# A change to a kernel

A Trainium2 kernel in Tile. Each change is traced through the code before it is run; then its result is given, and at the end why.

## The inputs

From the reference program:

~~~python
D_MODEL = 1024
BATCH = 1
SEQ = 1024
DEPTH = 1
N_META = 16
CONV_K = 4
RMS_EPS = 1e-6
L2_EPS = 1e-6
D_FF = 4 * D_MODEL
N_BRANCH = 3
GDN_HEADS = 8
GDN_DK = 128
GDN_DV = 128
GDN_CHUNK = 64
GDN_QK_W = GDN_HEADS * GDN_DK
GDN_V_W = GDN_HEADS * GDN_DV
SSD_HEADS = 16
SSD_HEAD_DIM = 64
SSD_INNER = SSD_HEADS * SSD_HEAD_DIM
SSD_GROUPS = 4
SSD_HPG = SSD_HEADS // SSD_GROUPS
SSD_STATE = 128
SSD_CHUNK = 128
SSD_CONV_DIM = SSD_INNER + 2 * SSD_GROUPS * SSD_STATE
SWA_Q_HEADS = 16
SWA_KV_HEADS = 4
SWA_REP = SWA_Q_HEADS // SWA_KV_HEADS
SWA_HEAD_DIM = 64
SWA_WINDOW = 128
SWA_Q_W = SWA_Q_HEADS * SWA_HEAD_DIM
SWA_KV_W = SWA_KV_HEADS * SWA_HEAD_DIM
IN_SIZES = (GDN_QK_W, GDN_QK_W, GDN_V_W, GDN_V_W, GDN_HEADS, GDN_HEADS,
            SSD_INNER, SSD_CONV_DIM, SSD_HEADS,
            SWA_Q_W, SWA_KV_W, SWA_KV_W,
            N_BRANCH * D_MODEL)
IN_W = sum(IN_SIZES)
kernel_name = "hybrid_gdn_ssd_swa_sink_block"
_first_inputs = setup_inputs
~~~

The reference program's inputs, by name, type and shape:

~~~text
x: float32 [1, 1024, 1024]
meta_tokens: float32 [16, 1024]
norm1_w: float32 [1, 1024]
w_in: float32 [1, 1024, 11808]
gdn_conv_w: float32 [1, 4, 3072]
gdn_a_log: float32 [1, 8]
gdn_dt_bias: float32 [1, 8]
gdn_norm_w: float32 [1, 128]
ssd_conv_w: float32 [1, 4, 2048]
ssd_conv_b: float32 [1, 2048]
ssd_dt_bias: float32 [1, 16]
ssd_a_log: float32 [1, 16]
ssd_d: float32 [1, 16]
ssd_norm_w: float32 [1, 1024]
swa_sinks: float32 [1, 16]
w_proj_gdn: float32 [1, 1024, 1024]
w_proj_ssd: float32 [1, 1024, 1024]
w_proj_swa: float32 [1, 1024, 1024]
w_out: float32 [1, 1024, 1024]
norm2_w: float32 [1, 1024]
w_up: float32 [1, 1024, 4096]
w_down: float32 [1, 4096, 1024]
final_norm_w: float32 [1024]
~~~

## The kernel

This version passes the check below. Parts that the changes do not touch are left out, as marked.

~~~python
from contextlib import ExitStack
import concourse.bass as bass
import concourse.tile as tile
from concourse import mybir
from concourse.masks import make_identity
F32 = mybir.dt.float32
F32R = mybir.dt.float32r
U32 = mybir.dt.uint32
AF = mybir.ActivationFunctionType
ALU = mybir.AluOpType
AX = mybir.AxisListType
PSUM = bass.MemoryType.PSUM
DRAM = bass.MemoryType.DRAM
P = 128
D = 1024
KT = D // P
SEQ = 1024
META = 16
T = SEQ + META
NB = SEQ // P
NC = NB + 1
GH = 8
SH = 16
SG = 4
NFF = 32
L2E = 1e-6
RMSE = 1e-6
CH_ALL = ((0, 348), (348, 346), (694, 346))
HALVES = ((0, 528), (528, T))
CH_REAL = ((META, 512), (META + 512, 512))
C_CONVG = 0
C_CONVS = C_CONVG + 96
C_CONVB = C_CONVS + 64
C_N1 = C_CONVB + 16
C_N2 = C_N1 + 8
C_GNW = C_N2 + 8
C_SNW = C_GNW + 1
C_DSK = C_SNW + 8
NCOL = C_DSK + 8
W_G = 0
W_S = 32
W_A = 56
W_M = 68
KW = SEQ + 4 * META
NM = 17
NPR = NFF // 2
HOIST = 2
WL, WR, WY, WS = 1800, 3200, 2000, 2200
def cs(c):
    return 0 if c == 0 else META + (c - 1) * P
class Trunk:
    def __init__(self, ctx, tc, I, out):
        self.ctx, self.tc, self.nc, self.I, self.out = ctx, tc, tc.nc, I, out
        nc = self.nc
        self.const = ctx.enter_context(tc.tile_pool(name="const", bufs=1))
        self.wst = ctx.enter_context(tc.tile_pool(name="wst", bufs=2))
        self.dram = ctx.enter_context(tc.tile_pool(name="scr", bufs=1, space=DRAM))
        self.pmm = ctx.enter_context(tc.tile_pool(name="pmm", bufs=3, space=PSUM))
        self.pcr = ctx.enter_context(tc.tile_pool(name="pcr", bufs=3, space=PSUM))
# ... lines 60 to 63 left out
        self.ident = const.tile([P, P], F32, name="ident")
        make_identity(nc, self.ident)
        self.tri = const.tile([P, P], F32, name="tri")
# ... lines 67 to 69 left out
        self.ones = const.tile([P, 1], F32, name="ones")
        nc.gpsimd.memset(self.ones, 1.0)
        self.pneg = const.tile([P, 16], F32, name="pneg")
        nc.gpsimd.memset(self.pneg, -0.5)
        self.ppos = const.tile([P, 16], F32, name="ppos")
        nc.gpsimd.memset(self.ppos, 0.5)
        self.cols = const.tile([P, NCOL], F32, name="cols")
        nc.scalar.dma_start(self.cols, I["cols"])
        self.hnw = const.tile([P, 9], F32, name="hnw")
        nc.vector.tensor_scalar(self.hnw, self.cols[:, C_GNW:C_GNW + 9], 0.5, None, op0=ALU.mult)
        self.hdk = const.tile([P, 8], F32, name="hdk")
        nc.vector.tensor_scalar(self.hdk, self.cols[:, C_DSK:C_DSK + 8], 0.5, None, op0=ALU.mult)
        self.sink = const.tile([P, SH], F32, name="sink")
        nc.scalar.dma_start(self.sink, I["sinks"].broadcast_to([P, SH]))
        self.yd = [self.dram.tile([KT, P, SEQ], F32, name=f"yd{b}") for b in range(3)]
        self.gad = self.dram.tile([3 * KT, P, SEQ], F32, name="gad")
        self.acd = self.dram.tile([NPR, 7, P, 512], F32, name="acd")
        self.hd = self.dram.tile([NB, P, D], F32, name="hd")
        self.rowd = self.dram.tile([32, NC, P], F32, name="rowd")
        self.ald = self.dram.tile([32, NC], F32, name="ald")
        self.frd = self.dram.tile([SG, NB, P], F32, name="frd")
    def open_psum(self):
        self.pbx.close()
        self.pbr = self.pbx.enter_context(self.tc.tile_pool(name="pbr", bufs=2, space=PSUM, reuse_waits="tile"))
    def pb(self, name):
        return self.pbr.tile([P, 512], F32, name=name, tag="pb", bufs=2)
    def pd(self, name):
        return self.pdr.tile([P, 512], F32, name=name, tag="pd", bufs=2)
    def pc(self, name):
        return self.pcr.tile([P, 512], F32, name=name, tag="pc", bufs=3)
    def split_w(self, src, name):
        nc = self.nc
        wr = self.wst.tile([P, KT, P], F32, name=name + "r", tag="wr")
        nc.sync.dma_start(wr.rearrange("p k c -> p (k c)"), src)
        wh = self.wst.tile([P, KT, P], F32R, name=name + "h", tag="wh")
        nc.scalar.activation(wh, wr, AF.Copy)
        wl = self.wst.tile([P, KT, P], F32R, name=name + "l", tag="wl")
        nc.gpsimd.tensor_tensor(wl, wr, wh.bitcast(F32), op=ALU.subtract)
        return wh, wl
    def half(self, tag, bufs, name, dt=F32R, pool=None):
        return (pool or self.lp).tile([P, 512], dt, name=name, tag=tag, bufs=bufs)
    def split_half(self, src, name, place, eng):
        nc = self.nc
        r = self.half("r", 4, name + "r", F32)
        nc.sync.dma_start(r, src)
        h, l = place(name + "h"), place(name + "l")
        nc.scalar.activation(h, r, AF.Copy)
        eng.tensor_tensor(l, r, h.bitcast(F32), op=ALU.subtract)
        return h, l
    def gemm(self, w, h, chunks, name, ptag="mm", bufs=3):
        nc = self.nc
        wh, wl = w
        hh, hl = h
        for c0, n in chunks:
            ps = self.pmm.tile([P, 512], F32, name=name, tag=ptag, bufs=3)
            seq = ((wh, hh), (wh, hl), (wl, hh))
            for i, (a, b) in enumerate(seq):
                for k in range(KT):
                    nc.tensor.matmul(ps[:, 0:n], a[:, k, :], b[k][:, c0:c0 + n],
# ... lines 129 to 131 left out
    def weave(self, steps):
        self.co, self.room = steps, 0
    def tick(self, n):
        if self.co is None:
            return
        self.room -= n
        if self.room <= 0:
            co, self.co = self.co, None
            w = next(co, None)
            if w is not None:
                self.co, self.room = co, w
    def drain(self):
        co, self.co = self.co, None
        if co is not None:
            for _ in co:
                pass
    def proj(self, t, chunks, name):
        w = self.split_w(self.I["win"][t], name)
        return self.gemm(w, (self.hnh, self.hnl), chunks, name)
    def stage_norm(self):
        nc, tc = self.nc, self.tc
        hnh = self.hn.tile([P, KT, T], F32R, name="hnh")
        hnl = self.hn.tile([P, KT, T], F32R, name="hnl")
# ... lines 155 to 157 left out
        n1b = xp.tile([P, D], F32, name="n1b", bufs=1)
        nc.scalar.dma_start(n1b, self.I["n1row"].broadcast_to([P, D]))
        ss = xp.tile([P, NC], F32, name="xss", bufs=1)
        nc.vector.memset(ss, 1.0)
        rs = xp.tile([P, NC], F32, name="xrs", bufs=1)
        xts = []
        for c in range(NC):
            n = META if c == 0 else P
            xt = xp.tile([P, D], F32, name="xt", bufs=NC)
# ... lines 167 to 169 left out
            sq = xp.tile([P, D], F32, name="xsq", bufs=1)
            nc.scalar.activation(sq[0:n], xt[0:n], AF.Square, accum_out=ss[0:n, c:c + 1])
        for c in range(NC):
# ... lines 173 to 179 left out
            xn = xp.tile([P, D], F32, name="xn", bufs=3)
# ... lines 181 to 195 left out
    def stage_small(self):
        nc, tc = self.nc, self.tc
        const = self.c2
        R = 32
        self.ngam = const.tile([P, NC, R], F32, name="ngam")
        self.eg = const.tile([P, NC, R], F32, name="eg")
        self.neg = const.tile([P, NC, GH], F32, name="neg")
        self.tail = const.tile([P, NC, R], F32, name="tail")
        self.egl = const.tile([P, R, NC], F32, name="egl")
        self.beta = const.tile([P, NC, GH], F32, name="beta")
        self.dt8 = const.tile([P, NC, SH], F32, name="dt8")
        sp = self.sp
        self.val = sp.tile([P, NC, R], F32, name="val")
        wr = sp.tile([P, KT, R], F32, name="wsr")
        nc.scalar.dma_start(wr.rearrange("p k c -> p (k c)"), self.I["wsm"])
        wh = sp.tile([P, KT, R], F32R, name="wsh")
        nc.vector.tensor_copy(wh, wr)
        wl = sp.tile([P, KT, R], F32R, name="wsl")
        nc.vector.tensor_tensor(wl, wr, wh.bitcast(F32), op=ALU.subtract)
        par = sp.tile([P, 3, R], F32, name="par")
        nc.scalar.dma_start(par.rearrange("p a r -> p (a r)"), self.I["par"].broadcast_to([P, 3 * R]))
        su = sp.tile([R, NC * P], F32, name="su", tag="su")
        for c0, n in CH_ALL:
            ps = self.pmm.tile([P, 512], F32, name="smm", tag="mm", bufs=3)
# ... lines 220 to 229 left out
        def t(name):
            return sp.tile(b3, F32, name=name)
# ... lines 232 to 243 left out
        s2 = t("s2")
        nc.vector.tensor_tensor(s2, s, s, op=ALU.mult)
# ... lines 246 to 253 left out
        fac = sp.tile([P, R], F32, name="fac")
# ... lines 255 to 266 left out
        rows = sp.tile([R, NC, P], F32, name="rows", tag="su")
        alr = sp.tile([R, NC], F32, name="alr")
# ... lines 269 to 281 left out
        alb = sp.tile([P, R, NC], F32, name="alb")
# ... lines 283 to 288 left out
    def bt(self, tag, name, shape=None):
        if tag in self.tags:
            return self.br.tile(shape or [P, T], F32, name=name, tag=tag, bufs=self.tags[tag])
        return self.bp.tile(shape or [P, T], F32, name=name, tag=tag, bufs=self.xtags[tag])
    def together(self, *gens):
        out = [None] * len(gens)
        live = list(range(len(gens)))
        while live:
            for i in list(live):
                try:
                    next(gens[i])
                except StopIteration as e:
                    out[i] = e.value
                    live.remove(i)
        return out
    def conv_silu(self, *args):
        return self.together(self.conv_steps(*args))[0]
    def conv_steps(self, wt, tag, wcol, bcol, name):
# ... lines 307 to 309 left out
        dst = self.bt(tag, name + "2")
        nc.gpsimd.memset(raw[:, 0:3], 0.0)
        for c0, n, ps in self.proj(wt, CH_ALL, name):
# ... lines 313 to 326 left out
        return dst
    def gate_silu(self, wt, dst, name):
        nc = self.nc
        for c0, n, ps in self.proj(wt, CH_REAL, name):
            th = self.bt("th", name + "th", [P, 528])[:, 0:512]
            nc.scalar.activation(th, ps, AF.Tanh, scale=0.5)
            nc.vector.scalar_tensor_tensor(dst[:, c0 - META:c0 - META + n], th, 1.0, ps,
                                           op0=ALU.add, op1=ALU.mult)
    def to_tok(self, src, name, nchunk=NC, pool=None):
        nc = self.nc
        for c0 in range(0, nchunk, 4):
            m = min(4, nchunk - c0)
            ps = (pool or self.pb)(name)
            for j in range(m):
                s = cs(c0 + j)
                nc.tensor.transpose(ps[:, j * P:(j + 1) * P], src[:, s:s + P], self.ident)
            yield c0, m, ps[:, 0:m * P].rearrange("p (c t) -> p c t", t=P)
    def rows_of(self, r, name):
        gm = self.bt("gm", name, [P, NC, P])
        self.nc.sync.dma_start(gm, self.rowd[r:r + 1].broadcast_to([P, NC, P]))
        return gm
    def gdn_in(self, h, i, tag, name):
        return self.conv_steps(W_G + 4 * h + i, tag, C_CONVG + 4 * (i * GH + h), None, name)
    def gdn_first(self):
        k2, v2 = self.together(self.gdn_in(0, 1, "k2", "k"), self.gdn_in(0, 2, "qv", "v"))
        return dict(h=0, k2=k2, v2=v2)
    def gdn_k(self, h):
        return dict(h=h, k2=self.together(self.gdn_in(h, 1, "k2", "k"))[0])
    def gdn_kr(self, st):
        nc, h, k2 = self.nc, st["h"], st["k2"]
        s = lambda nm, w=NC: self.sm.tile([P, w], F32, name=nm)
        pss = s("pss")
        kt = self.bt("kt", "kt", [P, NC, P])
        for c0, m, ps in self.to_tok(k2, "ktp"):
            nc.scalar.copy(kt[:, c0:c0 + m, :], ps)
            for c in range(c0, c0 + m):
                jk = self.sm.tile([P, P], F32, name="jk", bufs=1)
# ... lines 364 to 384 left out
        dm0 = self.sm.tile([32, 32], F32, name="dm0")
# ... lines 386 to 389 left out
        w0 = self.sm.tile([32, 32], F32, name="w0")
# ... lines 391 to 399 left out
        ps = self.pb("kk0")
# ... lines 401 to 404 left out
    def gdn_v(self, s):
        if "v2" not in s:
            s["v2"] = self.together(self.gdn_in(s["h"], 2, "qv", "v"))[0]
    def gdn_vr(self, s):
        nc, vsc, v2 = self.nc, s["vsc"], s["v2"]
        vt = self.bt("vt", "vt", [P, NC, P])
        for c0, m, ps in self.to_tok(v2, "vtp"):
            nc.vector.tensor_tensor(vt[:, c0:c0 + m, :], ps,
                                    vsc[:, c0:c0 + m].unsqueeze(2).broadcast_to([P, m, P]), op=ALU.mult)
        s["vt"] = vt
    def gdn_q(self, st):
        h = st["h"]
        st["q2"] = self.together(self.gdn_in(h, 0, "qv", "q"))[0]
    def gdn_qr(self, st):
        nc, q2, qt, k2, dm, bk = self.nc, st["q2"], st["qt"], st["k2"], st["dm"], st["bk"]
        s = lambda nm, w=NC: self.sm.tile([P, w], F32, name=nm)
# ... lines 421 to 432 left out
        for c0 in (1, 5):
# ... lines 434 to 437 left out
            for j in range(4):
                c = c0 + j
                jk = self.sm.tile([P, P], F32, name="jk", bufs=1)
# ... lines 441 to 444 left out
    def gdn_solve(self, s):
# ... lines 446 to 448 left out
        lbd = self.dram.tile([n_, 32, 32], F32, name="lbd", bufs=2)
        ubd = self.dram.tile([n_, 33, 32], F32, name="ubd", bufs=2)
# ... lines 451 to 469 left out
        tt = self.tt
        um = self.sm.tile([32, 32], F32, name="um")
# ... lines 472 to 480 left out
    def gdn_levels(self, s):
        nc = self.nc
        w, u, tt = s["w"], s["u"], self.tt
        def v(ps, lo, hi, t):
            return ps[lo:hi, 0:NB * t].rearrange("p (c t) -> p c t", t=t)
        q = self.bt("qs", "qs", [P, NB, 64])
        ps = self.pc("lq")
# ... lines 488 to 494 left out
        ps = self.pc("lu")
# ... lines 496 to 502 left out
        ps = self.pc("lt")
# ... lines 504 to 508 left out
        ps = self.pc("lq2")
# ... lines 510 to 515 left out
        ps = self.pc("lu2")
# ... lines 517 to 521 left out
    def gdn_scan(self, s):
        nc = self.nc
        h, vt, kt, u = s["h"], s["vt"], s["kt"], s["u"]
        S = None
        ms = self.sm.tile([P, NB], F32, name="ms")
        for c in range(NC):
# ... lines 528 to 531 left out
            else:
                ps = self.pc("ks")
                nc.tensor.matmul(ps[:, 0:P], s["k2"][:, cs(c):cs(c) + P], S, start=True, stop=True)
                rr = self.sm.tile([P, P], F32, name="rr")
# ... lines 536 to 542 left out
            y = self.sm.tile([P, P], F32, name="y")
# ... lines 544 to 546 left out
            if c < NC - 1:
                ps = self.pc("psn")
                nc.tensor.matmul(ps[:, 0:P], kt[0:n, c, :], y[0:n], start=True, stop=True)
                S2 = self.sm.tile([P, P], F32, name="S")
# ... lines 551 to 555 left out
                S = S2
            if c > 0:
# ... lines 558 to 561 left out
                sqo = self.sm.tile([P, P], F32, name="sqo", bufs=1)
# ... lines 563 to 565 left out
    def gdn_gate(self, s):
        s["g"] = self.bt("gt", "gt", [P, SEQ])
        self.gate_silu(W_G + 4 * s["h"] + 3, s["g"], "gg")
    def gdn_final(self, s):
        nc = self.nc
        h, vt, ms = s["h"], s["vt"], s["ms"]
        f0 = self.sm.tile([P, NB], F32, name="f0")
        nc.vector.scalar_tensor_tensor(f0, ms, 1.0 / P, s["qe"], op0=ALU.mult, op1=ALU.add)
        f = self.sm.tile([P, NB], F32, name="f")
# ... lines 575 to 608 left out
    def gdn_tail(self, s):
        yield from self.gdn_levels(s)
        yield from self.gdn_scan(s)
# ... lines 612 to 624 left out
    def ssd_b(self, st):
        g = st["g"]
        st["b2"] = self.conv_silu(W_S + 6 * g + 2, "qv", C_CONVS + 4 * (8 + g), C_CONVB + 8 + g, "b")
    def ssd_c(self, st):
        g = st["g"]
        st["c2"] = self.conv_silu(W_S + 6 * g + 3, "k2", C_CONVS + 4 * (12 + g), C_CONVB + 12 + g, "c")
    def ssd_bt(self, st):
        nc = self.nc
        btk = st["btk"] = self.bt("gm", "btk", [P, NC, P])
        for c0, m, ps in self.to_tok(st["b2"], "btp"):
            nc.scalar.copy(btk[:, c0:c0 + m, :], ps)
    def ssd_cb(self, st):
        nc, b2, c2 = self.nc, st["b2"], st["c2"]
        cb = st["cb"] = self.bt("qt", "cb", [P, NB, P])
        for c0 in (1, 5):
            ps = self.pb("cb")
            for j in range(4):
                a = cs(c0 + j)
                nc.tensor.matmul(ps[:, j * P:(j + 1) * P], b2[:, a:a + P], c2[:, a:a + P], start=True, stop=True)
            nc.scalar.copy(cb[:, c0 - 1:c0 + 3, :], ps.rearrange("p (c t) -> p c t", t=P))
    def ssd_x(self, st, t):
        g = st["g"]
        x2 = self.conv_silu(W_S + 6 * g + t, "kt", C_CONVS + 4 * (2 * g + t), C_CONVB + 2 * g + t, "x")
        st.setdefault("xs", []).append(x2)
# ... lines 649 to 652 left out
        for c0, m, ps in self.to_tok(st["xs"][t], "xtp"):
# ... lines 654 to 663 left out
    def ssd_z(self, st, t):
        z = self.bt("x4", "z", [P, SEQ])
        self.gate_silu(W_S + 6 * st["g"] + 4 + t, z, "z")
        st.setdefault("z", []).append(z)
# ... lines 668 to 704 left out
        nc, dms, xd, yt = self.nc, st["dms", t], st["xd"], st["yts"][t]
# ... lines 706 to 716 left out
    def ssd_feat(self, st, t):
        nc, g, x2, yt = self.nc, st["g"], st["xs"][t], st["yts"][t]
        for c0 in (1, 5):
            ps = self.pc("yfs")
            for j in range(4):
                nc.tensor.transpose(ps[:, j * P:(j + 1) * P], yt[:, c0 - 1 + j, :], self.ident)
            sl = x2[:, cs(c0):cs(c0) + 512]
            nc.vector.scalar_tensor_tensor(sl, sl, self.hdk[:, 2 * g + t:2 * g + t + 1], ps,
                                           op0=ALU.mult, op1=ALU.add)
        nc.gpsimd.tensor_tensor(x2[:, META:T], x2[:, META:T], st["z"][t], op=ALU.mult)
    def ssd_stats(self, st):
# ... lines 728 to 738 left out
        f1 = self.sm.tile([P, NB], F32, name="sf1")
        nc.vector.tensor_scalar(f1, sts[:, 0:NB], 1.0 / 1024.0, RMSE, op0=ALU.mult, op1=ALU.add)
        f = st["f"] = self.sm.tile([P, NB], F32, name="sf")
        nc.gpsimd.tensor_tensor(f, f1, self.pneg[:, 0:NB], op=ALU.pow)
    def ssd_row(self, st):
        nc, g = self.nc, st["g"]
        ps = self.pc("sfr")
        nc.tensor.transpose(ps[0:NB, 0:P], st["f"], self.ident)
        fr = self.sm.tile([NB, P], F32, name="sfr")
        nc.vector.tensor_copy(fr, ps[0:NB, 0:P])
        nc.sync.dma_start(self.frd[g], fr)
    def ssd_norm(self, st):
        nc, g = self.nc, st["g"]
        fb = self.bt("gt", "fb", [P, SEQ])
        nc.sync.dma_start(fb, self.frd[g].rearrange("c t -> (c t)").unsqueeze(0).broadcast_to([P, SEQ]))
        for t in range(2):
            x2 = st["xs"][t]
            nc.vector.scalar_tensor_tensor(x2[:, META:T], x2[:, META:T],
                                           self.hnw[:, 1 + 2 * g + t:2 + 2 * g + t], fb,
                                           op0=ALU.mult, op1=ALU.mult)
            nc.sync.dma_start(self.yd[1][2 * g + t], x2[:, META:T])
    def open_rest(self):
        self.px.close()
        self.px = ExitStack()
        self.bp = self.px.enter_context(self.tc.tile_pool(name="bp2", bufs=1, reuse_waits="tile"))
        nc = self.nc
        self.trim = self.bp.tile([P, P], U32, name="trim")
        trt = self.bt("hs", "trt", [P, P])
        nc.gpsimd.memset(trt, 1.0)
        nc.gpsimd.affine_select(out=trt, in_=trt, compare_op=ALU.is_ge, fill=0.0,
                                base=0, pattern=[[-1, P]], channel_multiplier=1)
        nc.vector.tensor_copy(self.trim, trt)
# ... lines 771 to 803 left out
    def swa_pair(self, pr, last):
# ... lines 805 to 807 left out
        for c0, n, ps in self.proj(wt, CH_ALL, "ak"):
            nc.scalar.copy(kf[:, c0:c0 + n], ps)
        ks = [self.br.tile([P, KW], F32R, name="ks0", tag="k2", bufs=self.tags["k2"]),
              self.br.tile([P, KW], F32R, name="ks1", tag="kt", bufs=self.tags["kt"])]
        kls = [self.br.tile([P, KW], F32R, name="kl0", tag="gm", bufs=self.tags["gm"]),
               self.br.tile([P, KW], F32R, name="kl1", tag="kt", bufs=self.tags["kt"])]
        def cat(t, rows):
            return [t[rows, 0:P], t[rows, P + META:P + META + 816].rearrange("p (g w) -> p g w", w=272)[:, :, 0:256],
                    t[rows, KW - P:KW], t[rows, P:KW].rearrange("p (g w) -> p g w", w=KW - P)[:, :, 0:META]]
# ... lines 817 to 839 left out
        for c0, n, ps in self.proj(wt + 1, CH_ALL, "av"):
            nc.scalar.copy(vf[:, c0:c0 + n], ps)
        vt = self.bt("vt", "vta", [P, NC, P])
        for c0, m, ps in self.to_tok(vf, "vap", NC, self.pc):
# ... lines 844 to 848 left out
        for r in range(4):
            qs = [self.br.tile([P, SEQ], F32R, name="qa", tag="qt", bufs=self.tags["qt"]),
                  self.bp.tile([P, SEQ], F32R, name="qb", tag="x4", bufs=self.xtags["x4"])]
            for c0, n, ps in self.proj(wt + 2 + r, CH_REAL, "aq"):
                ql = self.br.tile([P, 528], F32R, name="ql", tag="th", bufs=self.tags["th"])[:, 0:512]
# ... lines 854 to 862 left out
            def scores(n):
# ... lines 864 to 868 left out
                psc = self.pbr.tile([P, 2, 512], F32, name="sc", tag="ps2", bufs=1)
# ... lines 870 to 881 left out
                s2 = lambda nm: self.sm.tile([P, 2], F32, name=nm)
# ... lines 883 to 948 left out
    def stage_swa(self):
        pmc = self.bt("gt", "pmc", [P, 4, P])
        self.nc.gpsimd.memset(pmc, 0.0)
        self.pmc = [pmc[:, i, :] for i in range(4)]
        self.swa_pair(0, False)
        return self.swa_pair(1, True)
    def gate_w(self, b, m):
        return self.split_w(self.I["win"][W_M + KT * b + m], "mg")
    def merge_gates(self, b, ms, w=None):
        nc = self.nc
        for m in ms:
            for c0, n, ps in self.gemm(w or self.gate_w(b, m), (self.hnh, self.hnl), CH_REAL, "mgm"):
                t = self.tp.tile([P, 512], F32, name="gt", tag="t", bufs=4)
                nc.scalar.activation(t, ps, AF.Tanh, scale=0.5)
                self.gates[m, (c0 - META) // 512] = t
    def merge_load(self, b):
        place = lambda n: self.half("y", 4 * KT, n)
        self.y = [[self.split_half(self.yd[b][k][:, 512 * c:512 * c + 512], "y", place, self.nc.vector)
                   for c in range(2)] for k in range(KT)]
    def merge_proj(self, b, m):
        nc = self.nc
        wh, wl = self.split_w(self.I["wpr"][b, m], "wp")
        acc = [p("pr") for p in (self.pd, self.pc)]
# ... lines 972 to 977 left out
        for c, ps in enumerate(acc):
# ... lines 979 to 983 left out
            else:
                mg = self.mg[m, c]
                nc.vector.scalar_tensor_tensor(t, t, 1.0, ps, op0=ALU.add, op1=ALU.mult)
                nc.vector.tensor_tensor(mg, mg, t, op=ALU.add)
    def stage_merge(self, w2):
        self.mg = {}
        seq = [(b, m) for b in range(3) for m in range(KT)]
        for i, (b, m) in enumerate(seq):
            if m == 0:
                self.merge_load(b)
            if i < len(seq) - 2:
                self.merge_gates(seq[i + 2][0], (seq[i + 2][1],), w2 if i == 0 else None)
            self.merge_proj(b, m)
    def stage_out(self):
        nc = self.nc
        self.h2, mh, ml = [], {}, {}
        self.ur, self.uo = {}, {}
# ... lines 1001 to 1009 left out
        mm = lambda n: self.pmm.tile([P, 512], F32, name=n, tag="mm", bufs=3)
        for th in range(2):
            for q in range(2):
                acc = [(4 * th + i, p("pso")) for i, p in enumerate((mm, self.pc, self.pd, mm))]
                for k in range(KT):
                    place = ((lambda n: self.half("t", 4, n, pool=self.tp)) if k % 2 else
                             (lambda n: self.wst.tile([P, 512], F32R, name=n, tag="wh" if n[-1] == "h" else "wl")))
# ... lines 1017 to 1029 left out
    def row_scale(self, t):
        nc = self.nc
        s2 = self.lp.tile([P, 2], F32, name="ss2", tag="ss", bufs=4)
        for i in range(2):
            sq = self.half("t", 4, "sqm", F32, self.tp)
            nc.scalar.activation(sq, self.h2[t][:, 512 * i:512 * i + 512], AF.Square, accum_out=s2[:, i:i + 1])
        ss = self.lp.tile([P, 1], F32, name="ssm", tag="ss1", bufs=4)
        nc.vector.tensor_tensor(ss, s2[:, 0:1], s2[:, 1:2], op=ALU.add)
        nc.vector.tensor_scalar(ss, ss, 1.0 / D, RMSE, op0=ALU.mult, op1=ALU.add)
        return ss
    def h2tile(self, name, shape=(P, D), dt=F32):
        return self.rp.tile(list(shape), dt, name=name, tag="h2", bufs=NB)
    def y2(self, name, dt=F32):
        return self.half("y", 4 * KT, name, dt)
    def m2(self, name, dt=F32):
        return self.half("m", NM, name, dt)
    def d2(self, name, dt=F32):
        return self.half("d", 2 * KT, name, dt, self.rp)
    def t2(self, name, dt=F32):
        return self.half("t", 4, name, dt, self.tp)
    def r2(self, name, dt=F32):
        return self.half("r", 4, name, dt)
    def split(self, src, hi, lo, eng=None):
        nc = self.nc
        nc.scalar.activation(hi, src, AF.Copy)
        (eng or nc.vector).tensor_tensor(lo, src, hi.bitcast(F32), op=ALU.subtract)
        return hi, lo
    def u_prep(self, c):
        nc = self.nc
        self.hs = {}
        for t in range(4 * c, 4 * c + 4):
            nc.sync.dma_start(self.hd[t], self.h2[t])
            r = self.final_stats(t)
            if c:
                w = self.h2tile("hs")
                hs = [w[:, 0:512], w[:, 512:D]]
            else:
                hs = [self.y2("hs") for _ in range(2)]
            for i in range(2):
                nc.vector.tensor_scalar(hs[i], self.h2[t][:, 512 * i:512 * i + 512], r[:, 0:1], None, op0=ALU.mult)
            self.hs[t % 4] = hs
    def u_tile(self, c, k):
        nc = self.nc
        ps = self.pc("ups")
        for t in range(4):
            nc.tensor.transpose(ps[:, t * P:(t + 1) * P],
                                self.hs[t][k // 4][:, (k % 4) * P:(k % 4 + 1) * P], self.ident)
        n2 = self.cols[:, C_N2 + k:C_N2 + k + 1]
        u = self.ur[c, k] = self.y2("u") if c == 0 else (self.t2 if k < 4 else self.r2)("u")
        nc.scalar.activation(u, ps, AF.Copy, scale=n2)
        if c == 0:
            self.uo[0 if k < 4 else 1, k % 4] = self.split(u, self.y2("uh", F32R), self.y2("ul", F32R))
    def u_mix(self):
        nc = self.nc
        b11, b12, b21, b22 = ([self.ur[c, 4 * i + k] for k in range(4)] for i in range(2) for c in range(2))
        t2 = []
        for k in range(4):
            nc.vector.tensor_tensor(b11[k], b12[k], b11[k], op=ALU.subtract)
        for k in range(4):
            nc.vector.tensor_tensor(b12[k], b22[k], b12[k], op=ALU.subtract)
        for k in range(4):
            self.uo[2, k] = self.split(b22[k], self.y2("uh", F32R), self.y2("ul", F32R))
            nc.vector.tensor_tensor(b22[k], b22[k], b11[k], op=ALU.subtract)
            self.uo[5, k] = self.split(b22[k], self.m2("uh", F32R), self.d2("ul", F32R))
        for k in range(4):
            self.uo[4, k] = self.split(b11[k], self.m2("uh", F32R), self.d2("ul", F32R))
        for k in range(4):
            self.uo[6, k] = self.split(b12[k], self.m2("uh", F32R), self.d2("ul", F32R))
        for k in range(4):
            nc.vector.tensor_tensor(b21[k], b21[k], b22[k], op=ALU.subtract)
            self.uo[3, k] = self.split(b21[k], self.m2("uh", F32R), self.d2("ul", F32R))
    def up_mm(self, ps, w, p):
        wh, wl = w
        ops = [self.uo[p, k] for k in range(4)]
        for j, (x, y) in enumerate(((wh, 0), (wh, 1), (wl, 0))):
            for k in range(4):
                self.nc.tensor.matmul(ps, x[:, k * P:(k + 1) * P], ops[k][y], start=(j == 0 and k == 0),
                                      stop=(j == 2 and k == 3))
    def up_w1(self, j):
        w1 = self.wst.tile([P, D], F32, name="wu1", tag="wr")
        self.nc.sync.dma_start(w1, self.I["wup"][2 * j])
        return w1
    def up_first(self, w1):
        h, l = self.split(w1, self.wst.tile([P, D], F32R, name="wuh", tag="wh"),
                          self.wst.tile([P, D], F32R, name="wul", tag="wl"))
        return (h[:, 0:512], l[:, 0:512]), (h[:, 512:D], l[:, 512:D])
    def relu2(self, dst, src):
        self.nc.scalar.activation(dst, src, AF.Relu)
        self.nc.scalar.activation(dst, dst, AF.Square)
    def keep(self, j, i, src):
        self.nc.sync.dma_start(self.acd[j, i], src)
    def up_hoist(self, j):
        pa = self.pd("up1")
        a11, a12 = self.up_first(self.up_w1(j))
        self.up_mm(pa, a11, 0)
        pb = self.pmm.tile([P, 512], F32, name="up2", tag="mm", bufs=3)
        self.up_mm(pb, a12, 1)
        return pa, pb
    def up_pair(self, j, pre):
        nc = self.nc
        tt = nc.vector.tensor_tensor
        w1 = self.up_w1(j)
        w2 = self.h2tile("wu2")
        nc.sync.dma_start(w2, self.I["wup"][2 * j + 1])
        a = [w1[:, 0:512], w1[:, 512:D], w2[:, 0:512], w2[:, 512:D]]
        bank = (lambda n: self.pmm.tile([P, 512], F32, name=n, tag="mm", bufs=3))
        if pre is None:
            a11, a12 = self.up_first(w1)
            pa = self.pd("up1")
            self.up_mm(pa, a11, 0)
        else:
            pa, pb = pre
        x1 = self.t2("x1")
        nc.scalar.copy(x1, pa)
        ss = self.h2tile("ss")
        tt(ss[:, 0:512], a[2], a[3], op=ALU.add)
        tt(ss[:, 512:D], ss[:, 0:512], a[0], op=ALU.subtract)
        h, l = self.split(ss, self.h2tile("sh", dt=F32R), self.h2tile("sl", dt=F32R))
        s1, s2 = (h[:, 0:512], l[:, 0:512]), (h[:, 512:D], l[:, 512:D])
        if pre is None:
            pb = bank("up2")
            self.up_mm(pb, a12, 1)
        c11 = self.y2("c11")
        tt(c11, x1, pb, op=ALU.add)
        self.relu2(c11, c11)
        self.keep(j, 0, c11)
        p6 = bank("up6")
        self.up_mm(p6, s2, 5)
        u2 = self.t2("u2")
        tt(u2, x1, p6, op=ALU.add)
        p5 = self.pc("up5")
        self.up_mm(p5, s1, 4)
        u4 = self.t2("u4")
        tt(u4, u2, p5, op=ALU.add)
        st = self.h2tile("st")
        tt(st[:, 0:512], a[0], a[2], op=ALU.subtract)
        tt(st[:, 512:D], a[1], ss[:, 512:D], op=ALU.subtract)
        h, l = self.split(st, self.h2tile("sh", dt=F32R), self.h2tile("sl", dt=F32R))
        s3, s4 = (h[:, 0:512], l[:, 0:512]), (h[:, 512:D], l[:, 512:D])
        p7 = bank("up7")
        self.up_mm(p7, s3, 6)
        tt(u2, u2, p7, op=ALU.add)
        c22 = self.y2("c22")
        tt(c22, u2, p5, op=ALU.add)
        self.relu2(c22, c22)
        self.keep(j, 2, c22)
        p3 = self.pc("up3")
        self.up_mm(p3, s4, 2)
        c12 = self.y2("c12")
        tt(c12, u4, p3, op=ALU.add)
        self.relu2(c12, c12)
        s = self.y2("s3")
        tt(s, c11, c12, op=ALU.subtract)
        self.keep(j, 5, s)
        s = self.y2("s1")
        tt(s, c12, c22, op=ALU.add)
        self.keep(j, 3, s)
        sq = self.y2("s2")
        tt(sq, s, c11, op=ALU.subtract)
        self.keep(j, 4, sq)
        a22 = self.split(a[3], self.r2("wh", F32R), self.r2("wl", F32R))
        p4 = self.pc("up4")
        self.up_mm(p4, a22, 3)
        c21 = self.y2("c21")
        tt(c21, u2, p4, op=ALU.add)
        self.relu2(c21, c21)
        self.keep(j, 1, c21)
        s = self.y2("s4")
        tt(s, c21, sq, op=ALU.subtract)
        self.keep(j, 6, s)
    def stage_up(self):
        self.u_prep(1)
        pre = [self.up_hoist(0)]
        for k in range(4):
            self.u_tile(1, k)
            self.u_tile(1, k + 4)
        pre += [self.up_hoist(j) for j in range(1, HOIST)]
        self.u_mix()
        for j in range(NPR):
            self.up_pair(j, pre[j] if j < HOIST else None)
    def stage_down(self):
        nc = self.nc
        tt = nc.vector.tensor_tensor
        V = [self.d2("V") for _ in range(4)]
        E7 = [self.d2("E7") for _ in range(4)]
        for t in range(NB):
            self.h2[t] = self.h2tile(f"h3{t}")
# ... lines 1217 to 1219 left out
        mm = lambda n: self.pmm.tile([P, 512], F32, name=n, tag="mm", bufs=3)
        flip = 0
        nw = 0
        for p0, n in ((0, 6), (6, 5), (11, 5)):
            first, lastc = p0 == 0, p0 + n == NPR
            prs = range(p0, p0 + n)
            b1, b21, b22 = [], [], []
            for j in prs:
                w = self.wst.tile([P, D], F32, name="wd1", tag=("wr", "wh", "wl")[nw % 3])
                nw += 1
                nc.sync.dma_start(w, self.I["wdn"][2 * j])
                b1.append(w)
            for j in prs:
                for i, b in enumerate((b21, b22)):
                    w = self.m2("wd2")
                    nc.sync.dma_start(w, self.I["wdn"][2 * j + 1][:, 512 * i:512 * i + 512])
                    b.append(w)
            b11, b12 = [w[:, 0:512] for w in b1], [w[:, 512:D] for w in b1]
            T1 = [self.y2("T1") for _ in prs]
            def product(acc, ai, bs, mix=None, tail=False, eng=None):
                ops = []
                for i, j in enumerate(prs):
                    if mix:
                        mix(i)
                    r = (self.t2 if i % 2 else self.r2)("ar")
                    nc.sync.dma_start(r, self.acd[j, ai])
                    ah, al = self.split(r, self.y2("ah", F32R), self.y2("al", F32R))
                    wh, wl = self.split(bs[i], self.y2("wh", F32R), self.y2("wl", F32R), eng)
                    ops.append((ah, al, wh, wl))
                def mms(i, t):
                    ah, al, wh, wl = ops[i]
                    for m, (x, y) in enumerate(((ah, wh), (ah, wl), (al, wh))):
                        nc.tensor.matmul(acc[t], x[:, t * P:(t + 1) * P], y,
                                         start=(i == 0 and m == 0), stop=(i == n - 1 and m == 2))
                if tail:
                    for t in range(4):
                        for i in range(n):
                            mms(i, t)
                else:
                    for i in range(n):
                        for t in range(4):
                            mms(i, t)
            def accum(acc, *dst, fresh=False):
                for t in range(4):
                    for d in dst:
                        if fresh:
                            nc.scalar.copy(d[t], acc[t])
                        else:
                            tt(d[t], d[t], acc[t], op=ALU.add)
            def bank():
                nonlocal flip
                flip ^= 1
                return [mm("dn"), mm("dn"), mm("dn"), self.pd("dn")] if flip else                     [self.pc("dn"), self.pc("dn"), self.pc("dn"), self.pd("dn")]
            ps = bank()
            product(ps, 0, b11, eng=nc.gpsimd)
            accum(ps, V, fresh=first)
            accum(ps, C11)
            ps = bank()
            product(ps, 3, T1, mix=lambda i: tt(T1[i], b12[i], b11[i], op=ALU.subtract))
            accum(ps, C12, C22)
            ps = bank()
            product(ps, 1, b21, eng=nc.gpsimd)
            accum(ps, C11)
            ps = bank()
            product(ps, 6, b22, eng=nc.gpsimd)
            accum(ps, C12)
            ps = bank()
            product(ps, 4, T1, mix=lambda i: tt(T1[i], b22[i], T1[i], op=ALU.subtract))
            accum(ps, V)
            if lastc:
                for t in range(4):
                    tt(C12[t], C12[t], V[t], op=ALU.add)
            ps = bank()
            product(ps, 5, b22, mix=lambda i: tt(b22[i], b22[i], b12[i], op=ALU.subtract))
            accum(ps, E7, fresh=first)
            if lastc:
                fb = [self.d2("fnb") for _ in range(2)]
                for i in range(2):
                    nc.scalar.dma_start(fb[i], self.I["fnrow"][:, 512 * i:512 * i + 512].broadcast_to([P, 512]))
                for t in range(4):
# ... lines 1300 to 1302 left out
                for t in range(4):
                    self.final_apply(t, self.final_stats(t), fb)
            ps = bank()
            product(ps, 2, b21, mix=lambda i: tt(b21[i], b21[i], T1[i], op=ALU.subtract), tail=lastc)
            if not lastc:
                accum(ps, C21)
            else:
                for t in range(4):
                    tt(C21[t], C21[t], ps[t], op=ALU.add)
                    self.final_apply(4 + t, self.final_stats(4 + t), fb)
    def stage_mlp(self):
        self.stage_up()
        self.stage_down()
    def final_stats(self, t):
        ss = self.row_scale(t)
        r = self.lp.tile([P, 1], F32, name="rsf", tag="rsf", bufs=4)
        self.nc.gpsimd.tensor_tensor(r, ss, self.pneg[:, 0:1], op=ALU.pow)
        return r
    def final_apply(self, t, r, fb):
        nc = self.nc
        for i in range(2):
            h = self.h2[t][:, 512 * i:512 * i + 512]
            nc.vector.scalar_tensor_tensor(h, h, r[:, 0:1], fb[i], op0=ALU.mult, op1=ALU.mult)
            nc.sync.dma_start(self.out[t * P:(t + 1) * P, 512 * i:512 * i + 512], h)
    def open_branches(self):
        nc, tc = self.nc, self.tc
        self.br = self.pa.enter_context(tc.tile_pool(name="br", bufs=1, reuse_waits="tile"))
        self.tags = dict(raw=2, th=3, qv=1, gm=1, k2=2, kt=3, vt=2, dm=2, w=2, gt=1, qt=2)
        self.xtags = dict(lb=1, ub=1, xt=1, qs=1, x4=2, hs=3, vb=2)
    def open_gdn(self):
        nc, tc = self.nc, self.tc
        self.sm = self.pa.enter_context(tc.tile_pool(name="sm", bufs=2, reuse_waits="tile"))
        bp = self.bp = self.px.enter_context(tc.tile_pool(name="bp", bufs=1))
        self.tt = bp.tile([P, NB, 64], F32, name="tt")
        nc.vector.memset(self.tt, 0.0)
        n_ = 4 * NB + 1
        self.eye3 = bp.tile([3 * n_, 11, 32], F32, name="eye3")
        eyd = self.dram.tile([33, 32], F32, name="eyd")
# ... lines 1341 to 1344 left out
def build(ctx, tc, I, out):
    k = Trunk(ctx, tc, I, out)
    nc = tc.nc
    pool = lambda st, name, **kw: st.enter_context(tc.tile_pool(name=name, **{"bufs": 1, **kw}))
    ph, ps, px = ExitStack(), ExitStack(), ExitStack()
    k.px = ExitStack()
    k.pa = ExitStack()
# ... lines 1352 to 1371 left out
        w2 = k.gate_w(0, 2)
# ... lines 1373 to 1377 left out
        k.lp = pool(ctx, "lp", reuse_waits="tile")
# ... lines 1379 to 1384 left out
def layout(x, meta_tokens, norm1_w, w_in, gdn_conv_w, gdn_a_log, gdn_dt_bias, gdn_norm_w,
# ... lines 1386 to 1388 left out
    A = lambda a: np.asarray(a)
# ... lines 1390 to 1415 left out
    def tiles(m):
        kk, n = m.shape
        return c(m.reshape(kk // P, P, n // P, P).transpose(2, 1, 0, 3).reshape(n // P, P, kk))
# ... lines 1419 to 1438 left out
def kernel(**inputs):
    import concourse.bacc as bacc
    from concourse.bass_utils import run_bass_kernel_spmd
    nc = bacc.Bacc("TRN2", target_bir_lowering=False, num_devices=1)
    arrays = layout(**inputs)
    I = {k: nc.dram_tensor(f"in_{k}", v.shape, F32, kind="ExternalInput").ap() for k, v in arrays.items()}
    out = nc.dram_tensor("out", (SEQ, D), F32, kind="ExternalOutput").ap()
    with tile.TileContext(nc) as tc, ExitStack() as ctx:
        build(ctx, tc, I, out)
    r = run_bass_kernel_spmd(nc, [{f"in_{k}": v for k, v in arrays.items()}], core_ids=[0])
    return r.results[0]["out"].reshape(1, SEQ, D)
~~~

## The check

Each version is built for the chip and then run in the instruction-level simulator with its race detector on. The run must end, and the outputs must be finite and agree with the reference within bounds. A version can fail by a data race, a semaphore race, a deadlock, NaN or inf, wrong values, a read of memory that it has not written, or a refusal by the build. The simulator fills memory that was never written with NaN and refuses most reads of bytes that still belong to an earlier tile. Tile gives a tile its slot at its first write; tiles of one tag take their slots in the order in which the code first writes them, while other ready work may be reordered; a deadlock over slots is found when the kernel is built. The race detector takes semaphore waits and drains, with what follows from them, as order. Queue order serves between TensorE's matmuls and transposes, except in the row-tile case below; on another engine it does not order a compute instruction's write after an earlier compute instruction's read, whatever the distance. It also counts as data races, when nothing orders them, two engines on one PSUM bank and 32-partition quadrant, reads included; two matmuls from different row tiles of one tiling mode into one bank and quadrant; and two Pool instructions in which different Q7 cores both read or both write the same 16 partitions, the cores being counted from each operand's start partition. A wait on an engine's compute instruction covers its earlier compute instructions. Most reads of SBUF or PSUM bytes last written under another tensor's name are refused, padding included.

## Change 1, to the kernel above

~~~diff
--- before.py
+++ after.py
@@ -44,7 +44,7 @@
 KW = SEQ + 4 * META
 NM = 17
 NPR = NFF // 2
-HOIST = 2
+HOIST = 5
 WL, WR, WY, WS = 1800, 3200, 2000, 2200
 def cs(c):
     return 0 if c == 0 else META + (c - 1) * P
@@ -84,6 +84,7 @@
         self.yd = [self.dram.tile([KT, P, SEQ], F32, name=f"yd{b}") for b in range(3)]
         self.gad = self.dram.tile([3 * KT, P, SEQ], F32, name="gad")
         self.acd = self.dram.tile([NPR, 7, P, 512], F32, name="acd")
+        self.xd = self.dram.tile([HOIST, P, 512], F32, name="xd")
         self.hd = self.dram.tile([NB, P, D], F32, name="hd")
         self.rowd = self.dram.tile([32, NC, P], F32, name="rowd")
         self.ald = self.dram.tile([32, NC], F32, name="ald")
@@ -1082,22 +1083,24 @@
     def u_mix(self):
         nc = self.nc
         b11, b12, b21, b22 = ([self.ur[c, 4 * i + k] for k in range(4)] for i in range(2) for c in range(2))
-        t2 = []
-        for k in range(4):
-            nc.vector.tensor_tensor(b11[k], b12[k], b11[k], op=ALU.subtract)
-        for k in range(4):
-            nc.vector.tensor_tensor(b12[k], b22[k], b12[k], op=ALU.subtract)
-        for k in range(4):
-            self.uo[2, k] = self.split(b22[k], self.y2("uh", F32R), self.y2("ul", F32R))
-            nc.vector.tensor_tensor(b22[k], b22[k], b11[k], op=ALU.subtract)
-            self.uo[5, k] = self.split(b22[k], self.m2("uh", F32R), self.d2("ul", F32R))
-        for k in range(4):
-            self.uo[4, k] = self.split(b11[k], self.m2("uh", F32R), self.d2("ul", F32R))
-        for k in range(4):
-            self.uo[6, k] = self.split(b12[k], self.m2("uh", F32R), self.d2("ul", F32R))
-        for k in range(4):
-            nc.vector.tensor_tensor(b21[k], b21[k], b22[k], op=ALU.subtract)
-            self.uo[3, k] = self.split(b21[k], self.m2("uh", F32R), self.d2("ul", F32R))
+        def sub(dst, x, y):
+            for k in range(4):
+                nc.vector.tensor_tensor(dst[k], x[k], y[k], op=ALU.subtract)
+        def ops(p, x, hi, lo):
+            for k in range(4):
+                self.uo[p, k] = self.split(x[k], hi("uh", F32R), lo("ul", F32R))
+        sub(b11, b12, b11)
+        ops(4, b11, self.m2, self.d2)
+        yield
+        sub(b11, b22, b11)
+        ops(5, b11, self.m2, self.d2)
+        yield
+        sub(b12, b22, b12)
+        ops(6, b12, self.m2, self.d2)
+        yield
+        ops(2, b22, self.y2, self.y2)
+        sub(b21, b21, b11)
+        ops(3, b21, self.m2, self.d2)
     def up_mm(self, ps, w, p):
         wh, wl = w
         ops = [self.uo[p, k] for k in range(4)]
@@ -1124,41 +1127,51 @@
         self.up_mm(pa, a11, 0)
         pb = self.pmm.tile([P, 512], F32, name="up2", tag="mm", bufs=3)
         self.up_mm(pb, a12, 1)
-        return pa, pb
-    def up_pair(self, j, pre):
-        nc = self.nc
-        tt = nc.vector.tensor_tensor
+        x1 = self.m2("x1")
+        self.nc.scalar.copy(x1, pa)
+        self.nc.sync.dma_start(self.xd[j], x1)
+        c11 = self.m2("c11")
+        self.nc.vector.tensor_tensor(c11, x1, pb, op=ALU.add)
+        self.relu2(c11, c11)
+        self.keep(j, 0, c11)
+    def up_ss(self, j):
+        tt = self.nc.vector.tensor_tensor
         w1 = self.up_w1(j)
         w2 = self.h2tile("wu2")
-        nc.sync.dma_start(w2, self.I["wup"][2 * j + 1])
+        self.nc.sync.dma_start(w2, self.I["wup"][2 * j + 1])
         a = [w1[:, 0:512], w1[:, 512:D], w2[:, 0:512], w2[:, 512:D]]
-        bank = (lambda n: self.pmm.tile([P, 512], F32, name=n, tag="mm", bufs=3))
-        if pre is None:
-            a11, a12 = self.up_first(w1)
-            pa = self.pd("up1")
-            self.up_mm(pa, a11, 0)
-        else:
-            pa, pb = pre
-        x1 = self.t2("x1")
-        nc.scalar.copy(x1, pa)
         ss = self.h2tile("ss")
         tt(ss[:, 0:512], a[2], a[3], op=ALU.add)
         tt(ss[:, 512:D], ss[:, 0:512], a[0], op=ALU.subtract)
         h, l = self.split(ss, self.h2tile("sh", dt=F32R), self.h2tile("sl", dt=F32R))
-        s1, s2 = (h[:, 0:512], l[:, 0:512]), (h[:, 512:D], l[:, 512:D])
-        if pre is None:
+        return a, w1, ss, (h[:, 0:512], l[:, 0:512]), (h[:, 512:D], l[:, 512:D])
+    def up_pair(self, j, pre=None):
+        nc = self.nc
+        tt = nc.vector.tensor_tensor
+        bank = (lambda n: self.pmm.tile([P, 512], F32, name=n, tag="mm", bufs=3))
+        x1 = self.t2("x1")
+        c11 = self.y2("c11")
+        if j < HOIST:
+            a, w1, ss, s1, s2 = pre or self.up_ss(j)
+            nc.sync.dma_start(x1, self.xd[j])
+            nc.sync.dma_start(c11, self.acd[j, 0])
+        else:
+            a, w1, ss, s1, s2 = self.up_ss(j)
+            a11, a12 = self.up_first(w1)
+            pa = self.pd("up1")
+            self.up_mm(pa, a11, 0)
+            nc.scalar.copy(x1, pa)
             pb = bank("up2")
             self.up_mm(pb, a12, 1)
-        c11 = self.y2("c11")
-        tt(c11, x1, pb, op=ALU.add)
-        self.relu2(c11, c11)
-        self.keep(j, 0, c11)
+            tt(c11, x1, pb, op=ALU.add)
+            self.relu2(c11, c11)
+            self.keep(j, 0, c11)
+        p5 = self.pc("up5")
+        self.up_mm(p5, s1, 4)
         p6 = bank("up6")
         self.up_mm(p6, s2, 5)
         u2 = self.t2("u2")
         tt(u2, x1, p6, op=ALU.add)
-        p5 = self.pc("up5")
-        self.up_mm(p5, s1, 4)
         u4 = self.t2("u4")
         tt(u4, u2, p5, op=ALU.add)
         st = self.h2tile("st")
@@ -1199,14 +1212,30 @@
         self.keep(j, 6, s)
     def stage_up(self):
         self.u_prep(1)
-        pre = [self.up_hoist(0)]
+        self.up_hoist(0)
         for k in range(4):
             self.u_tile(1, k)
             self.u_tile(1, k + 4)
-        pre += [self.up_hoist(j) for j in range(1, HOIST)]
-        self.u_mix()
-        for j in range(NPR):
-            self.up_pair(j, pre[j] if j < HOIST else None)
+        self.up_hoist(1)
+        pre = None
+        for j, _ in enumerate(self.u_mix()):
+            if j == 0:
+                pre = self.up_ss(0)
+            self.up_hoist(2 + j)
+        self.up_pair(0, pre)
+        for j in range(1, NPR - 1):
+            self.up_pair(j)
+        self.down_head()
+        self.up_pair(NPR - 1)
+    def down_head(self):
+        self.w1s, self.a1s = [], []
+        for i in range(6):
+            w = self.wst.tile([P, D], F32, name="wd1", tag=("wr", "wh", "wl")[i % 3])
+            self.nc.gpsimd.dma_start(w, self.I["wdn"][2 * i])
+            self.w1s.append(w)
+            r = self.m2("ar")
+            self.nc.gpsimd.dma_start(r, self.acd[i, 0])
+            self.a1s.append(r)
     def stage_down(self):
         nc = self.nc
         tt = nc.vector.tensor_tensor
@@ -1224,11 +1253,14 @@
             first, lastc = p0 == 0, p0 + n == NPR
             prs = range(p0, p0 + n)
             b1, b21, b22 = [], [], []
-            for j in prs:
-                w = self.wst.tile([P, D], F32, name="wd1", tag=("wr", "wh", "wl")[nw % 3])
-                nw += 1
-                nc.sync.dma_start(w, self.I["wdn"][2 * j])
-                b1.append(w)
+            if first:
+                b1 = self.w1s
+            else:
+                for j in prs:
+                    w = self.wst.tile([P, D], F32, name="wd1", tag=("wr", "wh", "wl")[nw % 3])
+                    nw += 1
+                    nc.sync.dma_start(w, self.I["wdn"][2 * j])
+                    b1.append(w)
             for j in prs:
                 for i, b in enumerate((b21, b22)):
                     w = self.m2("wd2")
@@ -1236,16 +1268,23 @@
                     b.append(w)
             b11, b12 = [w[:, 0:512] for w in b1], [w[:, 512:D] for w in b1]
             T1 = [self.y2("T1") for _ in prs]
-            def product(acc, ai, bs, mix=None, tail=False, eng=None):
+            def prep(ai, bs, mix=None, eng=None):
                 ops = []
                 for i, j in enumerate(prs):
                     if mix:
                         mix(i)
-                    r = (self.t2 if i % 2 else self.r2)("ar")
-                    nc.sync.dma_start(r, self.acd[j, ai])
+                    if first and ai == 0:
+                        r = self.a1s[i]
+                    else:
+                        r = (self.t2 if i % 2 else self.r2)("ar")
+                        nc.sync.dma_start(r, self.acd[j, ai])
                     ah, al = self.split(r, self.y2("ah", F32R), self.y2("al", F32R))
                     wh, wl = self.split(bs[i], self.y2("wh", F32R), self.y2("wl", F32R), eng)
                     ops.append((ah, al, wh, wl))
+                return ops
+            def product(acc, *args, **kw):
+                run(acc, prep(*args, **kw))
+            def run(acc, ops, tail=False):
                 def mms(i, t):
                     ah, al, wh, wl = ops[i]
                     for m, (x, y) in enumerate(((ah, wh), (ah, wl), (al, wh))):
@@ -1296,6 +1335,7 @@
                 fb = [self.d2("fnb") for _ in range(2)]
                 for i in range(2):
                     nc.scalar.dma_start(fb[i], self.I["fnrow"][:, 512 * i:512 * i + 512].broadcast_to([P, 512]))
+                ops = prep(2, b21, mix=lambda i: tt(b21[i], b21[i], T1[i], op=ALU.subtract))
                 for t in range(4):
                     tt(E7[t], E7[t], V[t], op=ALU.add)
                     tt(C21[t], C21[t], E7[t], op=ALU.add)
@@ -1303,10 +1343,11 @@
                 for t in range(4):
                     self.final_apply(t, self.final_stats(t), fb)
             ps = bank()
-            product(ps, 2, b21, mix=lambda i: tt(b21[i], b21[i], T1[i], op=ALU.subtract), tail=lastc)
             if not lastc:
+                product(ps, 2, b21, mix=lambda i: tt(b21[i], b21[i], T1[i], op=ALU.subtract))
                 accum(ps, C21)
             else:
+                run(ps, ops, tail=True)
                 for t in range(4):
                     tt(C21[t], C21[t], ps[t], op=ALU.add)
                     self.final_apply(4 + t, self.final_stats(4 + t), fb)
~~~

### Trace

1. The hunks in order.
 - `HOIST` goes from 2 to 5.
 - `__init__`: new DRAM tile `xd` [5, 128, 512] F32, 1.25 MiB.
 - `u_mix`: becomes a generator with three yields. It touches tags "m", "d" and "y" and rewrites b11, b12 and b21 in a new order.
 - `up_hoist`: takes two "m" tiles (`x1`, `c11`), stores them to `xd[j]` and `acd[j, 0]`, and returns nothing.
 - `up_ss`: split out of `up_pair`; takes one "wr" and four "h2" tiles.
 - `up_pair`: loads x1 and c11 for j < 5, and moves `p5` (tag "pc") ahead of `p6` (tag "mm").
 - `stage_up`: hoists interleaved with `u_mix`; `down_head` called before the last pair.
 - `down_head`: six `wd1` tiles over tags "wr", "wh", "wl" and six `ar` tiles of tag "m", all by gpsimd DMA.
 - `stage_down`: the first group uses `self.w1s` and `self.a1s`; `product` becomes `prep` plus `run`; the last `prep` moves up.

2. `u_mix` arithmetic. The old code had b11' = b12−b11, b12' = b22−b12, operand 2 = b22, operand 5 = b22−b11', operand 4 = b11', operand 6 = b12', operand 3 = b21−(b22−b11'). The new code has `sub(b11, b12, b11)` and operand 4 = b11'. Then `sub(b11, b22, b11)` gives b22−b11', operand 5. `sub(b12, b22, b12)` gives operand 6, operand 2 takes the unmodified b22, and `sub(b21, b21, b11)` gives operand 3. All seven agree. Operand 4 is split before b11 is overwritten, and that overwrite is a tracked dependency on the tile.

3. Does the generator run to its end, and do the hoists cover 0 to 4? `up_hoist(0)` and `up_hoist(1)` are direct. `enumerate` yields j = 0, 1, 2, hence `up_hoist(2)`, `(3)`, `(4)`. The fourth `next` executes `ops(2, ...)` and `ops(3, ...)` before the loop ends. `xd[0..4]` is written, and `up_pair` reads it only for `j < HOIST`; `acd[j, 0]` is written by `self.keep(j, 0, c11)` in the same hoist. No index is left unwritten.

4. Tag "m", `NM = 17`. Are there enough slots through the hoists? Hoist tiles die after their stores. The persistent ones are the high halves of operands 4, 5, 6 and 3, four each, 16 in all. When `ops(6)` finishes, 12 are held, leaving 5 for `up_hoist(4)`'s two. After `ops(3)`, 16 are held and one is free. That count holds up to `down_head`. The readers of those 16 are `self.up_mm(p5, s1, 4)`, `(p6, s2, 5)`, `(p7, s3, 6)` and `(p4, a22, 3)` in every pair, pair 15 included, so they are released only after pair 15.

5. Tag "wr" across the mix. `wst` is opened with `bufs=2`, and no call printed for "wr", "wh" or "wl" overrides it. `pre = self.up_ss(0)` holds one "wr" tile until pair 0 finishes with `a[1]`. Hoists 2, 3 and 4 then take one "wr" tile each, which `up_first` finishes reading. With slots drawn from a free pool the second slot serves all three hoists. No "h2" tile is taken by a hoist, so the four of `up_ss(0)` stand beside the four `hs` tiles: 8 out of `bufs=NB` = 8.

6. `up_pair`'s middle. For j < 5, x1 and c11 are filled by `nc.sync.dma_start(x1, self.xd[j])` and its companion before `tt(u2, x1, p6, ...)` and `tt(s, c11, c12, ...)`. Moving `p5` before `p6` leaves its readers, u4 and c22, later than its write. The banks come from separate tags, "pc" and "mm", and two live tiles do not share a bank. Nothing wrong here.

7. `down_head`, its loop by hand: i = 0 "wr", i = 1 "wh", i = 2 "wl", i = 3 "wr", i = 4 "wh", i = 5 "wl". Two tiles per tag, which fills both slots of all three tags. `self.w1s` keeps them for `b1 = self.w1s`. The call stands here:
 `self.down_head()`
 `self.up_pair(NPR - 1)`
 What does pair 15 still request from those tags? Since 15 ≥ 5 it runs `a, w1, ss, s1, s2 = self.up_ss(j)`, which calls `up_w1` (tag "wr"), then `self.up_first(w1)` (tags "wh" and "wl").

8. First-write order in tag "wr" near the end is therefore w1 of pair 13, w1 of pair 14, wd1[0], wd1[3], w1 of pair 15. wd1[0] takes the slot freed by pair 13, wd1[3] the one freed by pair 14. The w1 of pair 15 needs wd1[0] or wd1[3] to be released. Can it be written before them instead? Tiles of one tag are first written in code order, so reordering cannot put it ahead.

9. When is wd1[0] released? Its readers are all in `stage_down`: `product(ps, 0, b11, ...)`, `tt(T1[i], b12[i], b11[i], ...)`, and last `tt(b22[i], b22[i], b12[i], op=ALU.subtract)`. The same holds for wd1[3]. Could those run before pair 15? `T1` and the splits are `y2` tiles, and tag "y" has c11, c22, c12, s3, s1, s2, c21 and s4 of pair 15 ahead of them in code order. The c11 of pair 15 is first written by `tt(c11, x1, pb, op=ALU.add)`, where x1 comes from `up_mm(pa, a11, 0)`, and a11 from w1 of pair 15. So T1 cannot be first written until w1 of pair 15 has been loaded. The cycle is: w1(15) waits for wd1[0] or wd1[3]; those wait for reads in `stage_down`; those reads write `y2` tiles that wait for c11(15); c11(15) waits for w1(15).

10. Is there a second, independent cycle in tag "m"? `down_head` asks for six `ar` tiles, and step 4 left one free slot. ar[1] waits for an operand tile that is last read by pair 15's matmuls. Pair 15 requests no "m" tile itself, so this wait alone would only delay the DMA. But the `wd2` tiles behind b22 follow `ar` in the same tag, and the last accessor of wd1[0] reads b22. That path also runs through pair 15, and thus through w1(15). It closes the loop a second time.

11. Tag "wh" gives a third: wd1[1] and wd1[4] fill it, and `wuh` of pair 15 comes after them with the same dependence on `stage_down`. The cycles do not depend on timing.

12. Remaining places. `nw` stays 0 for the first group; the second group starts again at "wr", after six tiles, matching 6 % 3 = 0. `run` is defined before `product` is called. For the last group, `ops = prep(2, b21, ...)` comes after the product that last used T1, and `run(ps, ops, tail=True)` reuses it in order. The gpsimd loads of `acd[i, 0]` read rows already stored for i = 0 to 5: hoists 0 to 4, and pair 5 by `keep`. `stage_down`'s left-out lines between `h2tile` and `mm` do not touch the cycle, whose every edge is printed.

13. Weighing. The arithmetic and the stored rows are sound. The prefetch of the down weights takes both slots of "wr", "wh" and "wl" ahead of pair 15, which needs those tags to produce the values that let the weights be consumed. Every schedule that keeps first-write order meets it, and a deadlock over slots is found during the build, before anything runs. The forecast is a deadlock, D.

Verdict before the run: it deadlocks (chance of passing: 4 in 100).

### Result

The version deadlocked.

~~~text
DeadlockException: Deadlock detected!
Tile ar_21101 (needed by I-21102, InstDMACopy from kernel.py::1237) is waiting for a slot of tag 'm' of pool 'lp' (bufs=17); all of that tag's slots are held by ar_21097, uh_18723, uh_18727, uh_18731, uh_18735, uh_18794, uh_18798, uh_18802, uh_18806, uh_18854, uh_18858, uh_18862, uh_18866, uh_18930, uh_18934, uh_18938, uh_18942.
Tile wu1_21121 (needed by I-21122, InstDMACopy from kernel.py::1113) is waiting for a slot of tag 'wr' of pool 'wst' (bufs=2); all of that tag's slots are held by wd1_21095, wd1_21107.
Tile ar_21509 (needed by I-21510, InstDMACopy from kernel.py::1280) is waiting for a slot of tag 'r' of pool 'lp' (bufs=4); all of that tag's slots are held by ar_21465, ar_21487, wh_21249, wl_21250.
If the tiles on a line above must be live at the same time, raise bufs= for their tag or give some of them another tag.
  line 1487, in kernel: with tile.TileContext(nc) as tc, ExitStack() as ctx:
~~~

## Trying a fix

Steps 7 to 9 found it: wd1_21095 and wd1_21107 are wd1[0] and wd1[3], holding both "wr" slots against wu1_21121, w1 of pair 15. Step 10 covers the "m" line: ar_21097 plus sixteen operand tiles make 17. Pair 15 must claim its weight tiles first.

~~~diff
--- before.py
+++ after.py
@@ -1226,6 +1226,6 @@
         for j in range(1, NPR - 1):
             self.up_pair(j)
+        self.up_pair(NPR - 1)
         self.down_head()
-        self.up_pair(NPR - 1)
     def down_head(self):
         self.w1s, self.a1s = [], []
~~~

Pair 15 now claims "wr", "wh" and "wl" before any wd1, so its operands die independently of the down stage. wd1[0] can still load into pair 14's freed slot, which keeps the prefetch. In "m", six ar and twelve wd2 make 18 against 17, but ar[0] dies at its split, which needs no wd2. The first product's 24 "y" tiles fit in 32. A fault hidden later, around the moved prep, is the remaining risk. Chance of passing: 86 in 100.

The patched version passed the check.

The run confirms that the order of the two calls was the fault; the patched version was not run on a chip. The patch cures the deadlock for the check. It gives up the place of the `wd1` and `ar` loads ahead of pair 15 in code order: wd1[3] can now be written only once w1 of pair 14 and w1 of pair 15 have both been released, since wd1[0] takes one of their two "wr" slots. The moved last `prep` passed with the rest, but no run tested it alone.

## Why change 1 failed

The deciding rule is stated with the check: tiles of one tag are first written in code order, so w1 of pair 15 cannot overtake the `wd1` tiles. `wst` has `bufs=2`, and what would free them depends on that same w1. Before the change, the first `wd1` write stood in `stage_down`, after the last pair had claimed its "wr", "wh" and "wl" tiles.

On a chip. The build stops while the instructions are being ordered, so no program exists and nothing reaches a chip.

The trace in hindsight. The forecast of a deadlock was right. Steps 7 to 9 decided it, and they hold. The message confirms the counts of steps 4 and 8. It names no "wh" or "wl" wait, so step 11's third cycle rests on the code alone; `wuh` cannot be reached while w1 of pair 15 waits. The second cycle in step 10 also runs through that w1. The patched version still lets later `ar` tiles wait in "m" for pair 15's operands, but as a delay only. The "r" wait was not foreseen: its slots include `wh` and `wl` tiles of pair 15 that its matmuls had not yet read. Step 12 rested partly on left-out `stage_down` lines.

To carry over. When a prefetch is moved ahead of a last producer, list every tag it fills and check whether that producer still requests a slot of those tags, since first writes within a tag keep code order. A slot wait is only a delay if what frees the slot does not depend on the waiter.
